# A change to a kernel

A Trainium2 kernel in raw Bass. Each change is traced through the code before it is run; then its result is given, and at the end why.

## The inputs

From the reference program:

~~~python
D_MODEL = 1024
BATCH = 1
SEQ = 512
DEPTH = 1
N_META = 16
GLA_HEADS = 4
GLA_DK = 128
GLA_DV = 256
GLA_RANK = 16
GLA_TAU = 16.0
CHUNK = 64
QK_W = GLA_HEADS * GLA_DK
V_W = GLA_HEADS * GLA_DV
CONV_WIDTH = 31
CONV_CH = D_MODEL
N_GROUPS = 8
EXPERTS_PER_GROUP = 8
N_EXPERTS = N_GROUPS * EXPERTS_PER_GROUP
TOP_K = 2
D_EXPERT = 512
MOE_BLOCK = 128
EPS = 1e-6
IN_SPLITS = [QK_W, QK_W, V_W, V_W, GLA_RANK, 2 * CONV_CH, 2 * D_MODEL]
D_IN = int(sum(IN_SPLITS))
IN_OFFSETS = [int(o) for o in np.cumsum(IN_SPLITS)[:-1]]
kernel_name = "gla_conformer_conv_hier_moe_block"
_drawn_inputs = setup_inputs
def setup_inputs(seed: int = 0) -> dict:
    key = jax.random.key(seed)
    ks = jax.random.split(key, 24)
    f32 = jnp.float32
    nrm = lambda k, shape, s: jax.random.normal(k, shape, f32) * s
    Dp = DEPTH
    return {
        "x": nrm(ks[0], (BATCH, SEQ, D_MODEL), 1.0),
        "meta": nrm(ks[1], (N_META, D_MODEL), 1.0),
        "norm1_g": 1.0 + nrm(ks[2], (Dp, D_MODEL), 0.02),
        "w_in": nrm(ks[3], (Dp, D_MODEL, D_IN), D_MODEL ** -0.5),
        "w_decay_up": nrm(ks[4], (Dp, GLA_RANK, QK_W), GLA_RANK ** -0.5),
        "b_decay": nrm(ks[5], (Dp, QK_W), 0.1),
        "gla_norm_g": 1.0 + nrm(ks[6], (Dp, V_W), 0.02),
        "conv_w": nrm(ks[7], (Dp, CONV_WIDTH, CONV_CH), CONV_WIDTH ** -0.5),
        "conv_b": nrm(ks[8], (Dp, CONV_CH), 0.02),
        "conv_ln_g": 1.0 + nrm(ks[9], (Dp, CONV_CH), 0.02),
        "conv_ln_b": nrm(ks[10], (Dp, CONV_CH), 0.02),
        "w_pw2": nrm(ks[11], (Dp, CONV_CH, D_MODEL), CONV_CH ** -0.5),
        "b_gate": nrm(ks[12], (Dp, 2 * D_MODEL), 0.02),
        "w_out": nrm(ks[13], (Dp, D_MODEL, D_MODEL), D_MODEL ** -0.5),
        "norm2_g": 1.0 + nrm(ks[14], (Dp, D_MODEL), 0.02),
        "w_router_group": nrm(ks[15], (Dp, D_MODEL, N_GROUPS), D_MODEL ** -0.5),
        "b_router_group": nrm(ks[16], (Dp, N_GROUPS), 0.01),
        "w_router_expert": nrm(ks[17], (Dp, D_MODEL, N_EXPERTS), D_MODEL ** -0.5),
        "b_router_expert": nrm(ks[18], (Dp, N_EXPERTS), 0.01),
        "w_exp_gate": nrm(ks[19], (Dp, N_EXPERTS, D_MODEL, D_EXPERT), D_MODEL ** -0.5),
        "w_exp_up": nrm(ks[20], (Dp, N_EXPERTS, D_MODEL, D_EXPERT), D_MODEL ** -0.5),
        "w_exp_down": nrm(ks[21], (Dp, N_EXPERTS, D_EXPERT, D_MODEL), D_EXPERT ** -0.5),
        "final_norm_g": 1.0 + nrm(ks[22], (D_MODEL,), 0.02),
    }
def setup_inputs(seed=0):
    import zlib
    import numpy as np
    out = dict(_drawn_inputs(seed))
    spreads = {}
    factors = {'gla_norm_g': 3.537,
     'conv_b': 2.725,
     'conv_ln_g': 3.01,
     'conv_ln_b': 3.46,
     'b_gate': 4.933,
     'norm2_g': 2.843,
     'b_router_group': 3.911,
     'b_router_expert': 3.723,
     'final_norm_g': 2.827}
    for name, (base, spread) in spreads.items():
        noise = np.random.default_rng([zlib.crc32(name.encode()), seed]).standard_normal(out[name].shape)
        drawn = base * np.exp(spread * noise) if base else spread * noise
        out[name] = __import__('jax').numpy.asarray(drawn.astype(out[name].dtype))
    for name, factor in factors.items():
        out[name] = (out[name] * factor).astype(out[name].dtype)
    return out
~~~

## The kernel

This version passes the check below. Parts that the changes do not touch are left out, as marked.

~~~python
import numpy as np
import concourse.bass as bass
from concourse import mybir
from contextlib import ExitStack
FP = mybir.dt.float32
I32 = mybir.dt.int32
U8 = mybir.dt.uint8
P = 128
D = 1024
KT = D // P
T = 512
META = 16
L = T + META
HALF = L // 2
NT = T // P
H, DK, DV = 4, 128, 256
TAPS = 31
EPS = 1e-6
TAU = 16.0
NG, EPG = 8, 8
NE = NG * EPG
DE = 512
CAP = 64
NX = T * 2 // CAP - 1
NBLK = NE + NX + 1
LEVELS = [64, 32, 16, 8, 4, 2, 1]
Q0, K0, V0, OG0, DL0, GV0, GG0, GA0, GB0 = 0, 512, 1024, 2048, 3072, 3088, 4112, 5136, 6160
R_N1, R_GLA, R_CB, R_LG, R_LB, R_BG, R_BD, R_END = 0, 8, 16, 24, 32, 40, 56, 60
def program(nc, x, meta, norm1_g, w_in, w_decay_up, b_decay, gla_norm_g, conv_w, conv_b, conv_ln_g,
            conv_ln_b, w_pw2, b_gate, w_out, norm2_g, w_rg, b_rg, w_re, b_re, w_eg, w_eu, w_ed,
            final_g, out):
    ALU = mybir.AluOpType
    ACT = mybir.ActivationFunctionType
    AX = mybir.AxisListType
    ctx = ExitStack()
    with ctx:
        sems = {}
        def sem(name):
            if name not in sems:
                sems[name] = ctx.enter_context(nc.semaphore(name))
            return sems[name]
        cst_i = ctx.enter_context(nc.sbuf_tensor("cst_i", [P, 2, P], I32))
        masks = ctx.enter_context(nc.sbuf_tensor("masks", [P, 8, P], U8))
        idx_pair = ctx.enter_context(nc.sbuf_tensor("idx_pair", [P, NBLK // 2], I32))
        idx_over = ctx.enter_context(nc.sbuf_tensor("idx_over", [CAP, 16], I32))
        idx_now = ctx.enter_context(nc.sbuf_tensor("idx_now", [P, 1], I32))
        pos_i = ctx.enter_context(nc.sbuf_tensor("pos_i", [P, 2, NT], I32))
        over_e = ctx.enter_context(nc.sbuf_tensor("over_e", [P, 17], I32))
        ARENA = 52000
        arena = ctx.enter_context(nc.sbuf_tensor("arena", [P, ARENA], FP))
        PS = ctx.enter_context(nc.psum_tensor("PS", [P, 8, 512], FP))
        y_d = nc.dram_tensor("y_rows", (NBLK * CAP, D), FP).ap()
        hn2_d = nc.dram_tensor("hn2_rows", (T, D), FP).ap()
        top = [0]
        def take(n):
            at = top[0]
            top[0] += n
            assert top[0] <= ARENA, top
            return at
        def view(at, n, pattern=None, parts=P, **kw):
            v = arena[0:parts, at:at + n]
            return v.rearrange(pattern, **kw) if pattern else v
        RING = take(3 * 4096)
        HNT = take(KT * L)
        UB = take(8 * 542)
        CV = take(8 * T)
        QF = take(H * T)
        KF = take(H * L)
        BF = take(H * L)
        VB = take(NT * D)
        VM = take(D)
        GTB = take(8 * T)
        EB = take(6 * 512)
        SC = take(2 * 512)
        SB = take(D)
        QE = take(2 * 512)
        KD = take(512)
        OT = take(D)
        OSQ = take(D)
        RST = take(512)
        TH = take(2 * 512)
        PRM = take(320)
        IDN = take(P)
        ONE = take(P)
        MEAN = take(P)
        LTM = take(P)
        SMALL = take(64)
        NHALF = take(1)
        ELAST = take(4 * 4)
        WDL = take(KT * 16)
        TOKID = take(4)
        IOTA = take(NBLK)
        ring = [view(RING + 4096 * s, 4096, "p (k c) -> p k c", k=KT) for s in range(3)]
        hnT = view(HNT, KT * L, "p (k t) -> p k t", k=KT)
        U = view(UB, 8 * 542, "p (k t) -> p k t", k=8)
        cv = view(CV, 8 * T, "p (k t) -> p k t", k=8)
        Qf = view(QF, H * T, "p (h t) -> p h t", h=H)
        Kf = view(KF, H * L, "p (h t) -> p h t", h=H)
        Bf = view(BF, H * L, "p (h t) -> p h t", h=H)
        V = view(VB, NT * D, "p (c v) -> p c v", c=NT)
        Vm = view(VM, D, parts=META)
        GT = view(GTB, 8 * T, "p (k t) -> p k t", k=8)
        E = [view(EB + 512 * i, 512, "p (h t) -> p h t", h=H) for i in range(6)]
        scT = [view(SC + 512 * i, 512, "p (h t) -> p h t", h=H) for i in range(2)]
        S = view(SB, D, "p (h v) -> p h v", h=H)
        qe = [view(QE + 512 * i, 512, "p (h t) -> p h t", h=H) for i in range(2)]
        kd = view(KD, 512, "p (h t) -> p h t", h=H)
        o_t = view(OT, D, "p (b t) -> p b t", b=8)
        o_sq = view(OSQ, D, "p (b t) -> p b t", b=8)
        rst = view(RST, 512)
        th = [view(TH + 512 * i, 512) for i in range(2)]
        prm = view(PRM, 320)
        ident = view(IDN, P)
        ones = view(ONE, P)
        mean_w = view(MEAN, P)
        before = view(LTM, P)
        ss = view(SMALL, 8)
        rs = view(SMALL + 8, 8)
        nhalf = view(NHALF, 1)
        elast = [view(ELAST + 4 * i, 4, "p (h o) -> p h o", o=1) for i in range(4)]
# ... lines 121 to 128 left out
        glu_t = [view(EB + 528 * i, 528) for i in range(4)]
        wup = view(OT, 512, parts=16)
        dlow = view(OSQ, L, parts=16)
        def cw(t, c):
            return prm[:, 8 * t + c:8 * t + c + 1]
        PB = TAPS * 8
        def par(row, c):
            return prm[:, PB + row + c:PB + row + c + 1]
# ... lines 137 to 145 left out
        rt = [GTB]
        def arr(n, pattern=None, **kw):
            at = rt[0]
            rt[0] += n
            assert rt[0] <= GTB + 8 * T
            return view(at, n, pattern, **kw)
# ... lines 152 to 168 left out
        A = [arr(256, "p (i e) -> p i e", i=NT) for _ in range(2)]
# ... lines 170 to 174 left out
        OR = [arr(256, "p (i r) -> p i r", i=NT) for _ in range(2)]
        AB = [arr(4 * NBLK, "p (i b) -> p i b", i=NT) for _ in range(2)]
# ... lines 177 to 180 left out
        WB = [HNT, RING]
# ... lines 182 to 196 left out
        for c0 in (K0, Q0, V0, V0 + 512, GA0, GA0 + 512, OG0, OG0 + 512, GB0, GB0 + 512):
            chunks.append([(win_c[:, :, c0:c0 + 512], 0, 512)])
        for w in (w_pw2, w_out):
            wv = w.rearrange("(k p) c -> p k c", p=P)
            for j in range(2):
                chunks.append([(wv[:, :, 512 * j:512 * j + 512], 0, 512)])
        C_K, C_Q, C_V, C_GATES, C_PW, C_OUT = 4, 5, 6, 8, 14, 16
        loaded = [0, 0, 0]
        chunk_at = []
        for n, parts in enumerate(chunks):
            loaded[n % 3] += 16 * len(parts)
            chunk_at.append(loaded[n % 3])
        chunk_end = [("pair_done", 4 * n + 4) for n in range(5)] + [("single_done", n) for n in (4, 9, 14)]
        chunk_end += [("single_done", 14 + 4 * n + 4) for n in range(10)]
        def used(eng, n):
            eng.wait_ge(sem(chunk_end[n][0]), chunk_end[n][1])
        tasks = [("kdm", 0), ("Sm", 0)]
        for c in range(NT):
            body = [("lv", c, i) for i in range(7)] + [("diag", c)]
            if c:
                body.insert(2, ("ss", c - 1))
            if c < NT - 1:
                body.append(("kd", c))
            body.append(("o", c))
            if c < NT - 1:
                body.append(("S", c))
            tasks += body
        tasks.append(("ss", NT - 1))
        e_tasks = [t for t in tasks if t[0] in ("kdm", "lv", "kd")]
        s_tasks = [t for t in tasks if t[0] in ("kdm", "lv", "diag", "kd", "ss")]
        a_tasks = [t for t in tasks if t[0] in ("Sm", "o", "S")]
        NSLOT = 24
        slots = [[] for _ in range(NSLOT)]
        left = list(tasks)
        for b in range(3, NSLOT):
            n = 2 if b < 9 else -(-len(left) // (NSLOT - b))
            for _ in range(min(n, len(left))):
                slots[b].append(left.pop(0))
        assert not left
        GA_BLOCKS, OG_BLOCKS = range(0, 8), range(8, 16)
        freed = []
        counts = {"sgl_act": 0, "sgl_dve": 0}
        def use(by):
            counts[by] += 1
            freed.append((by, counts[by]))
        for _ in range(4 + 10 + 8):
            use("sgl_act")
# ... lines 244 to 249 left out
        def linker(eng, name):
            count = [0]
            s = sem(name)
            def link(ins):
                count[0] += 1
                ins.then_inc(s, 1)
                eng.wait_ge(s, count[0])
            return link
# ... lines 258 to 263 left out
            def chunk(n):
                for src, a, b in chunks[n]:
                    sp.dma_start(ring[n % 3][:, :, a:b], src).then_inc(sem(f"chunk_loaded{n % 3}"), 16)
# ... lines 267 to 282 left out
            def expert(buf, e, s):
                ws = bass.ds(e, 1)
                sp.dma_start(wgu[buf][:, :, 0, :], w_eg[ws].rearrange("o (p k) f -> p (o k) f", k=KT)).then_inc(sem("gu_loaded" + s), 16)
                sp.dma_start(wgu[buf][:, :, 1, :], w_eu[ws].rearrange("o (p k) f -> p (o k) f", k=KT)).then_inc(sem("gu_loaded" + s), 16)
            def expert_down(buf, e, s):
                sp.dma_start(wdn[buf], w_ed[bass.ds(e, 1)].rearrange("o (j p) d -> p (o j) d", p=P)).then_inc(sem("dn_loaded" + s), 16)
# ... lines 289 to 317 left out
        def _(pe):
# ... lines 319 to 337 left out
            def next_pair():
                u = pair[0]
                pair[0] += 1
                if u >= 4:
                    pe.wait_ge(sem("pair_free"), u - 3)
                return 2 * (u % 4)
            def proj528(w, cols, rows=P):
                b = next_pair()
                for k in range(KT):
                    for hf in range(2):
                        t = pe.matmul(PS[0:rows, b + hf, 0:HALF], w[:, k, cols], hnT[:, k, HALF * hf:HALF * hf + HALF],
                                      start=(k == 0), stop=(k == KT - 1))
                t.then_inc(sem("pair_done"), 1)
                return t
            def chunk_ready(n):
                pe.wait_ge(sem(f"chunk_loaded{n % 3}"), chunk_at[n])
                return ring[n % 3]
# ... lines 355 to 363 left out
            proj528(wdl, slice(0, 16), rows=16)
            pe.wait_ge(sem("dlow_ready"), 1)
            pe.wait_ge(sem("wup_loaded"), 16)
            for h in range(H):
                b = next_pair()
                for hf in range(2):
                    t = pe.matmul(PS[:, b + hf, 0:HALF], wup[:, P * h:P * h + P], dlow[:, HALF * hf:HALF * hf + HALF],
                                  start=True, stop=True)
                t.then_inc(sem("pair_done"), 1)
            pe.wait_ge(sem("pair_free"), pair[0])
            single = [0]
            def next_single():
                u = single[0]
                single[0] += 1
                if u >= 4:
                    s, n = freed[u - 4]
                    pe.wait_ge(sem(s), n)
                return u % 4
            def proj512(w, c, moving):
                b = next_single()
                for k in range(KT):
                    t = pe.matmul(PS[:, b, :], w[:, k, P * c:P * c + P], moving[:, k, 0:T], start=(k == 0), stop=(k == KT - 1))
                t.then_inc(sem("single_done"), 1)
                return t
            w = chunk_ready(C_Q)
            for h in range(H):
                proj512(w, h, hnT)
            pe.wait_ge(sem("conv_done"), 8)
            for k in range(8):
                t = pe.matmul(PS[:, 6, :], mean_w, cv[:, k, :], start=(k == 0), stop=(k == 7))
            t.then_inc(sem("ln_mean"), 1)
            for j in range(2):
                w = chunk_ready(C_V + j)
                for i in range(NT + 1):
                    rows = P if i < NT else META
                    b = next_single()
                    for k in range(KT):
                        t = pe.matmul(PS[0:rows, b, :], hnT[:, k, P * i:P * i + rows], w[:, k, :], start=(k == 0), stop=(k == KT - 1))
                    t.then_inc(sem("single_done"), 1)
                if j == 0:
                    for k in range(8):
                        pe.wait_ge(sem("ln_sq"), k + 1)
                        t = pe.matmul(PS[:, 7, :], mean_w, th[k % 2], start=(k == 0), stop=(k == 7))
                        t.then_inc(sem("ln_sq_used"), 1)
            n_e, n_s, n_a = [0], [0], [0]
            def attend(t):
                kind, c = t[0], t[1]
                if kind in ("kdm", "lv", "diag", "kd", "ss"):
                    s = n_s[0]
                    n_s[0] += 1
                    bank = 4 + s % 2
                    if s >= 2:
                        pe.wait_ge(sem("score_taken"), s - 1)
                if kind in ("kdm", "lv", "kd"):
                    ei = n_e[0]
                    n_e[0] += 1
                    pe.wait_ge(sem("e_mul"), ei + 1)
                    ev = E[ei % 6]
                if kind == "kdm":
                    for h in range(H):
                        m = pe.transpose(PS[0:META, bank, P * h:P * h + P], ev[:, h, 0:META], ident)
                elif kind == "kd":
                    for h in range(H):
                        m = pe.transpose(PS[:, bank, P * h:P * h + P], ev[:, h, :], ident)
                elif kind == "lv":
                    for h in range(H):
                        m = pe.matmul(PS[:, bank, P * h:P * h + P], ev[:, h, :], ev[:, h, :], start=True, stop=True)
                elif kind == "diag":
                    for h in range(H):
                        m = pe.matmul(PS[:, bank, P * h:P * h + P], Kf[:, h, P * c:P * c + P], Qf[:, h, P * c:P * c + P],
                                      start=True, stop=True)
                elif kind == "ss":
                    pe.wait_ge(sem("o_sq"), c + 1)
                    sq = o_sq.rearrange("p (h b) t -> p h b t", h=H)
                    for vb in range(2):
                        m = pe.matmul(PS[:, bank, :].rearrange("p (h t) -> p h t", h=H), ones, sq[:, :, vb, :], start=(vb == 0), stop=(vb == 1))
                if kind in ("kdm", "lv", "diag", "kd", "ss"):
                    m.then_inc(sem("score_done"), 1)
                    return
                a = n_a[0]
                n_a[0] += 1
                if a >= 1:
                    pe.wait_ge(sem("acc_taken"), a)
                pe.wait_ge(sem("score_taken"), n_s[0])
                if kind == "o":
                    pe.wait_ge(sem("qe_ready"), c + 1)
                    for h in range(H):
                        for vb in range(2):
                            j = 2 * h + vb
                            o = PS[:, 6 + j // 4, P * (j % 4):P * (j % 4) + P]
                            pe.matmul(o, S[:, h, P * vb:P * vb + P], qe[c % 2][:, h, :], start=True, stop=False)
                            m = pe.matmul(o, V[:, c, P * j:P * j + P], scT[c % 2][:, h, :], start=False, stop=True)
                else:
                    rows = META if kind == "Sm" else P
                    vs = Vm if kind == "Sm" else V[:, c, :]
                    for h in range(H):
                        m = pe.matmul(PS[:, 6 + h // 2, DV * (h % 2):DV * (h % 2) + DV], kd[0:rows, h, :], vs[0:rows, DV * h:DV * h + DV],
                                      start=True, stop=True)
                m.then_inc(sem("acc_done"), 1)
            for b in range(NSLOT):
                n = C_GATES + b // 4
                if b % 4 == 0:
                    w = chunk_ready(n)
                proj512(w, b % 4, hnT)
                if b == 3:
                    pe.wait_ge(sem("ln_read"), 2)
                    pe.wait_ge(sem("sgl_act"), 14)
                for t_ in slots[b]:
                    attend(t_)
            pe.wait_ge(sem("u_final"), 8)
            for b in range(8):
                if b % 4 == 0:
                    w = chunk_ready(C_PW + b // 4)
                proj512(w, b % 4, cv)
            pe.wait_ge(sem("mix_ready"), 8)
            for j in range(2):
# ... lines 480 to 514 left out
            def turn_rows():
                xv = xg.rearrange("r (p k) -> r k p", k=KT)
                for k in range(KT):
                    t = pe.transpose(PS[:, k // 4, P * (k % 4):P * (k % 4) + P], xv[:, k, :], ident)
                return t
            def gate_up(buf, col0, bank):
                for k in range(KT):
                    for g in range(2):
                        t = pe.matmul(PS[CAP * g:CAP * g + CAP, bank, :].rearrange("p (a f) -> p a f", a=2),
                                      xT[:, k, col0:col0 + CAP], wgu[buf][:, k, :, 256 * g:256 * g + 256],
                                      start=(k == 0), stop=(k == KT - 1))
                return t
            def turn_h(buf, bank):
                for b in range(2):
                    t = pe.transpose(PS[:, bank, P * b:P * b + P], hS[buf][:, P * b:P * b + P], ident)
                return t
            def down(buf, bank):
                for j in range(4):
                    for g in range(2):
                        t = pe.matmul(PS[CAP * g:CAP * g + CAP, bank, :], hT[buf][:, j % 2, j // 2, :],
                                      wdn[buf][:, j, 512 * g:512 * g + 512], start=(j == 0), stop=(j == 3))
                return t
# ... lines 537 to 576 left out
        def _(act):
# ... lines 578 to 587 left out
            for i in range(NT + 1):
                src = x0[:, i, :] if i < NT else xm
                n = P if i < NT else META
                act.wait_ge(sem(f"x_loaded{i}" if i < NT else "meta_loaded"), 16)
                link(act.activation(junk[0:n, :], src, ACT.Square, accum_out=ss[0:n, i:i + 1]))
                act.nop().then_inc(sem("ss_ready"), 1)
            for i in range(NT + 1):
# ... lines 595 to 597 left out
                if i >= 2:
                    act.wait_ge(sem("xT_done"), i - 1)
                act.activation(xs[i % 2][0:n, :], src, ACT.Copy, scale=rs[0:n, i:i + 1]).then_inc(sem("xs_ready"), 1)
            act.wait_ge(sem("prm_ready"), 1)
            u = 0
            def pair_view(u, rows=P):
                b = 2 * (u % 4)
                return PS[0:rows, b:b + 2, 0:HALF]
            def split(t):
                return t.rearrange("p (a t) -> p a t", a=2)
# ... lines 608 to 622 left out
            link(act.activation(split(dlow), pair_view(u, 16), ACT.Copy))
            act.nop().then_inc(sem("dlow_ready"), 1)
            act.nop().then_inc(sem("pair_free"), 1)
            u += 1
# ... lines 627 to 637 left out
            for h in range(H):
                act.wait_ge(sem("single_done"), s + 1)
                act.activation(Qf[:, h, :], PS[:, s % 4, :], ACT.Copy, scale=float(DK) ** -0.5).then_inc(sem("sgl_act"), 1)
                s += 1
            def values(j):
                nonlocal s
                for i in range(NT + 1):
                    act.wait_ge(sem("single_done"), s + 1)
                    n = P if i < NT else META
                    dst = V[:, i, 512 * j:512 * j + 512] if i < NT else Vm[:, 512 * j:512 * j + 512]
                    act.activation(dst, PS[0:n, s % 4, :], ACT.Copy).then_inc(sem("sgl_act"), 1)
                    s += 1
            for k in range(8):
                act.wait_ge(sem("ln_centred"), k + 1)
                if k >= 2:
                    act.wait_ge(sem("ln_sq_used"), k - 1)
                act.activation(th[k % 2], cv[:, k, :], ACT.Square).then_inc(sem("ln_sq"), 1)
                if k == 1:
                    values(0)
            for k in range(8):
                act.wait_ge(sem("ln_scaled"), k + 1)
                if k >= 2:
                    act.wait_ge(sem("u_final"), k - 1)
                act.activation(th[k % 2], cv[:, k, :], ACT.Tanh, scale=par(R_LG, k), bias=par(R_LB, k)).then_inc(sem("ln_tanh"), 1)
                if k == 1:
                    values(1)
            n_e = 0
            for b in range(NSLOT):
                for t in slots[b]:
                    if t[0] in ("kdm", "lv", "kd"):
                        act.wait_ge(sem("e_sub"), n_e + 1)
                        ev = E[n_e % 6]
                        if t[0] == "kdm":
                            ev = ev[:, :, 0:META]
                        act.activation(ev, ev, ACT.Exp, scale=1.0 / TAU).then_inc(sem("e_exp"), 1)
                        n_e += 1
                    if t[0] == "lv" and t[2] == 0:
                        c = t[1]
                        if c == 0:
                            act.wait_ge(sem("over_zeroed"), 16 * ((NBLK - NE) * CAP // P))
                        if c >= 2:
                            act.wait_ge(sem("acc_done"), a_tasks.index(("o", c - 2)) + 1)
                        act.activation(elast[c], Bf[:, :, P * c + P - 1:P * c + P], ACT.Exp, scale=1.0 / TAU)
                        act.activation(qe[c % 2], Bf[:, :, P * c:P * c + P], ACT.Exp, scale=1.0 / TAU).then_inc(sem("qe_exp"), 1)
                act.wait_ge(sem("single_done"), s + 1)
                bank = PS[:, s % 4, :]
                s += 1
                if b in GA_BLOCKS:
                    act.activation(GT[:, b, :], bank, ACT.Tanh, scale=0.5, bias=par(R_BG, b)).then_inc(sem("sgl_act"), 1)
                elif b in OG_BLOCKS:
                    k = b - 8
                    if k >= 2:
                        act.wait_ge(sem("sgl_dve"), k - 1)
                    else:
                        act.wait_ge(sem("u_final"), 8)
                    act.activation(th[k % 2], bank, ACT.Tanh, scale=0.5).then_inc(sem("og_tanh"), 1)
                else:
                    if b == 16:
                        act.wait_ge(sem("conv_done"), 8)
                    act.activation(U[:, b - 16, 0:T], bank, ACT.Tanh, scale=0.5, bias=par(R_BG, 8 + b - 16)).then_inc(sem("sgl_act"), 1)
            for i in range(NT):
                act.wait_ge(sem("h_ready"), i + 1)
# ... lines 700 to 703 left out
                act.wait_ge(sem("rs2_ready"), i + 1)
                act.activation(hn2[:, i, :], xr[:, i, :], ACT.Copy, scale=rs[:, i:i + 1]).then_inc(sem("hn2_scaled"), 1)
            act.wait_ge(sem("group_diff"), 1)
            act.activation(eg, eg, ACT.Exp).then_inc(sem("group_exp"), 1)
# ... lines 708 to 750 left out
            for i in range(NT):
# ... lines 752 to 754 left out
                act.wait_ge(sem("rs3_ready"), i + 1)
                act.activation(fin[i], xr[:, i, :], ACT.Copy, scale=rs[:, i:i + 1]).then_inc(sem("fin_scaled"), 1)
        @block.gpsimd
        def _(pool):
            link = linker(pool, "pool_order")
            link(pool.memset(ident, 0.0))
            pool.affine_select(out=ident, in_=ident, compare_op=ALU.not_equal, fill=1.0, base=0,
                               pattern=[[-1, P]], channel_multiplier=1).then_inc(sem("const_ready"), 1)
            pool.memset(ones, 1.0).then_inc(sem("const_ready"), 1)
            pool.memset(mean_w, 1.0 / D).then_inc(sem("const_ready"), 1)
            link(pool.memset(before, 1.0))
            pool.affine_select(out=before, in_=before, compare_op=ALU.is_gt, fill=0.0, base=0,
# ... lines 767 to 769 left out
            pool.iota(iota, pattern=[[1, NBLK]], base=0, channel_multiplier=0, allow_small_or_imprecise_dtypes=True)
            pool.iota(tokid, pattern=[[P, NT]], base=0, channel_multiplier=1, allow_small_or_imprecise_dtypes=True)
            pool.memset(U[:, :, 0:14], 0.0)
            pool.memset(nhalf, -0.5)
# ... lines 774 to 777 left out
            for j in range((NBLK - NE) * CAP // P):
                pool.dma_start(y_d[NE * CAP + P * j:NE * CAP + P * j + P, :], view(QE, D)).then_inc(sem("over_zeroed"), 16)
            def rsqrt(v, wait, n, done, rows=P):
                pool.wait_ge(sem(wait), n)
                pool.tensor_tensor(v, v, nhalf[0:rows, :].to_broadcast([rows, v.shape[-1]]), ALU.pow).then_inc(sem(done), 1)
            for i in range(NT + 1):
                n = P if i < NT else META
                rsqrt(rs[0:n, i:i + 1], "ms_ready", i + 1, "rs_ready", n)
            for c in range(8):
                v, g = glu_t[c % 2], glu_t[2 + c % 2]
                pool.wait_ge(sem("pair_free"), 2 * c + 2)
                link(pool.tensor_tensor(g, g, v, ALU.mult))
                pool.tensor_tensor(U[:, c, 30:542], g[:, 0:T], v[:, 0:T], ALU.add)
                pool.tensor_tensor(U[:, c, 14:30], g[:, T:L], v[:, T:L], ALU.add).then_inc(sem("u_ready"), 1)
            rsqrt(rst, "ln_read", 2, "ln_rstd")
            n_e = 0
            for b in range(NSLOT):
                for t in slots[b]:
                    c = t[1]
                    if t[0] in ("kdm", "lv", "kd"):
                        ev = E[n_e % 6]
                        pool.wait_ge(sem("e_exp"), n_e + 1)
                        if t[0] == "kdm":
                            m = pool.tensor_tensor(ev[:, :, 0:META], ev[:, :, 0:META], Kf[:, :, T:L], ALU.mult)
                        elif t[0] == "kd":
                            m = pool.tensor_tensor(ev, ev, Kf[:, :, P * c:P * c + P], ALU.mult)
                        else:
                            w = LEVELS[t[2]]
                            e4 = ev.rearrange("p h (g a w) -> p h g a w", a=2, w=w)
# ... lines 807 to 811 left out
                        n_e += 1
                    if t[0] == "lv" and t[2] == 0:
                        pool.wait_ge(sem("qe_exp"), c + 1)
                        pool.tensor_tensor(qe[c % 2], qe[c % 2], Qf[:, :, P * c:P * c + P], ALU.mult).then_inc(sem("qe_ready"), 1)
                    if t[0] == "o":
                        pool.wait_ge(sem("acc_taken"), a_tasks.index(t) + 1)
                        if c >= 1:
                            pool.wait_ge(sem("score_done"), s_tasks.index(("ss", c - 1)) + 1)
                        pool.tensor_tensor(o_sq, o_t, o_t, ALU.mult).then_inc(sem("o_sq"), 1)
                    if t[0] == "ss":
                        rsqrt(rst, "score_taken", s_tasks.index(t) + 1, "o_rstd")
                if b in GA_BLOCKS:
                    pool.wait_ge(sem("sgl_act"), 14 + b + 1)
                    pool.tensor_scalar(GT[:, b, :], GT[:, b, :], 1.0, None, ALU.add).then_inc(sem("ga_ready"), 1)
            pool.wait_ge(sem("g2_loaded"), 16)
            for i in range(NT):
                rsqrt(rs[:, i:i + 1], "ms2_ready", i + 1, "rs2_ready")
                pool.wait_ge(sem("hn2_scaled"), i + 1)
                pool.tensor_tensor(hn2[:, i, :], hn2[:, i, :], g2b, ALU.mult).then_inc(sem("hn2_ready"), 1)
                pool.wait_ge(sem("hn2_ready"), i + 1)
                pool.dma_start(hn2_d[P * i:P * i + P, :], hn2[:, i, :]).then_inc(sem("hn2_stored"), 16)
            def gather(nth, first):
                if not first:
                    pool.wait_ge(sem("rows_turned"), nth - 1)
                pool.tensor_copy(idx_now[:, :], idx_pair[:, bass.ds(nth - 1, 1)]).then_inc(sem("idx_now"), 1)
                pool.wait_ge(sem("tables_ready"), 1)
                pool.wait_ge(sem("idx_now"), nth)
                pool.indirect_dma_start(xg, None, hn2_d, bass.IndirectOffsetOnAxis(ap=idx_now[:, 0:1], axis=0)).then_inc(sem("rows_gathered"), 16)
            pool.wait_ge(sem("hn2_stored"), 16 * NT)
            pool.wait_ge(sem("hn2T_done"), NT)
# ... lines 842 to 846 left out
            with pool.If(flag > 0):
                pool.wait_ge(sem("rows_turned"), NE // 2)
                pool.wait_ge(sem("gu_used1"), NE // 2)
                with pool.Fori(0, NX) as i:
# ... lines 851 to 854 left out
                    pool.wait_ge(sem("idx_now_over"), nth)
                    pool.indirect_dma_start(xg[0:CAP, :], None, hn2_d, bass.IndirectOffsetOnAxis(ap=idx_now[0:CAP, 0:1], axis=0)).then_inc(sem("rows_gathered_over"), 16)
            with pool.Else():
                pool.nop()
            pool.wait_ge(sem("y_all"), 1)
            pool.wait_ge(sem("gu_used0"), NE // 2)
            for i in range(NT):
                for k in range(2):
                    pool.indirect_dma_start(yt[2 * i + k], None, y_d, bass.IndirectOffsetOnAxis(ap=pos_i[:, k, i:i + 1], axis=0)).then_inc(sem(f"y_back{2 * i + k}"), 16)
            for i in range(NT):
                rsqrt(rs[:, i:i + 1], "ms3_ready", i + 1, "rs3_ready")
        @block.vector
        def _(dve):
# ... lines 868 to 879 left out
            for i in range(NT + 1):
                n = P if i < NT else META
                dve.wait_ge(sem("ss_ready"), i + 1)
                dve.tensor_scalar(rs[0:n, i:i + 1], ss[0:n, i:i + 1], 1.0 / D, EPS, ALU.mult, ALU.add).then_inc(sem("ms_ready"), 1)
            dve.wait_ge(sem("prm_turned"), 1)
            link(dve.tensor_copy(prm[:, 0:PB + R_END], PS[:, 7, 0:PB + R_END]))
# ... lines 886 to 902 left out
            for c in range(8):
                dve.wait_ge(sem("u_ready"), c + 1)
                link(dve.tensor_scalar(cv[:, c, :], U[:, c, 0:T], cw(0, c), par(R_CB, c), ALU.mult, ALU.add))
                for t in range(1, TAPS):
                    m = dve.scalar_tensor_tensor(out=cv[:, c, :], in0=U[:, c, t:t + T], scalar=cw(t, c), in1=cv[:, c, :],
                                                 op0=ALU.mult, op1=ALU.add)
                    if t < TAPS - 1:
                        link(m)
                m.then_inc(sem("conv_done"), 1)
            for h in range(H):
                dve.wait_ge(sem("decay_logs"), h + 1)
# ... lines 914 to 916 left out
                for c in range(NT + 1):
                    a, n = P * c, P if c < NT else META
                    m = dve.tensor_tensor_scan(Bf[:, h, a:a + n], ones[:, 0:n], Bf[:, h, a:a + n], 0.0, ALU.mult, ALU.add)
            link(m)
            dve.wait_ge(sem("ln_mean"), 1)
            for k in range(8):
                m = dve.tensor_tensor(cv[:, k, :], cv[:, k, :], PS[:, 6, :], ALU.subtract)
                m.then_inc(sem("ln_centred"), 1)
            dve.nop().then_inc(sem("ln_read"), 1)
            dve.wait_ge(sem("ln_sq_used"), 8)
            dve.tensor_scalar(rst, PS[:, 7, :], EPS, None, ALU.add).then_inc(sem("ln_read"), 1)
            dve.wait_ge(sem("ln_rstd"), 1)
            for k in range(8):
                dve.tensor_tensor(cv[:, k, :], cv[:, k, :], rst, ALU.mult).then_inc(sem("ln_scaled"), 1)
            for k in range(8):
                dve.wait_ge(sem("ln_tanh"), k + 1)
                link(dve.tensor_scalar(cv[:, k, :], cv[:, k, :], par(R_LG, k), par(R_LB, k), ALU.mult, ALU.add))
                dve.scalar_tensor_tensor(out=cv[:, k, :], in0=th[k % 2], scalar=1.0, in1=cv[:, k, :],
                                         op0=ALU.add, op1=ALU.mult).then_inc(sem("u_final"), 1)
            n_e, n_s, n_a = [0], [0], [0]
            def differences(t):
                c = t[1]
                ei = n_e[0]
                n_e[0] += 1
                if ei >= 6:
                    dve.wait_ge(sem("score_done"), s_tasks.index(e_tasks[ei - 6]) + 1)
                ev = E[ei % 6]
                if t[0] in ("kdm", "kd"):
                    a, n = (T, META) if t[0] == "kdm" else (P * c, P)
                    m = dve.tensor_tensor(ev[:, :, 0:n], Bf[:, :, a + n - 1:a + n].to_broadcast([P, H, n]), Bf[:, :, a:a + n], ALU.subtract)
                else:
                    w = LEVELS[t[2]]
                    e4 = ev.rearrange("p h (g a w) -> p h g a w", a=2, w=w)
                    b4 = Bf[:, :, P * c:P * c + P].rearrange("p h (g a w) -> p h g a w", a=2, w=w)
                    ref = b4[:, :, :, 0, w - 1:w].to_broadcast([P, H, 64 // w, w])
                    dve.tensor_tensor(e4[:, :, :, 0, :], ref, b4[:, :, :, 0, :], ALU.subtract)
                    m = dve.tensor_tensor(e4[:, :, :, 1, :], b4[:, :, :, 1, :], ref, ALU.subtract)
                m.then_inc(sem("e_sub"), 1)
            def take(t):
                kind, c = t[0], t[1]
                if kind in ("kdm", "lv", "diag", "kd", "ss"):
                    s = n_s[0]
                    n_s[0] += 1
                    bank = PS[:, 4 + s % 2, :].rearrange("p (h t) -> p h t", h=H)
                    dve.wait_ge(sem("score_done"), s + 1)
                    if kind in ("lv", "diag"):
                        lv = t[2] if kind == "lv" else 7
                        mk = masks[:, lv, :].rearrange("p (o t) -> p o t", o=1).broadcast_to([P, H, P])
                        if lv == 0 and c >= 2:
                            dve.wait_ge(sem("acc_done"), a_tasks.index(("o", c - 2)) + 1)
                        dve.copy_predicated(scT[c % 2], mk, bank).then_inc(sem("score_taken"), 1)
                        dve.wait_ge(sem("score_taken"), s + 1)
                    elif kind == "ss":
                        dve.tensor_scalar(rst, PS[:, 4 + s % 2, :], 1.0 / DV, EPS, ALU.mult, ALU.add).then_inc(sem("score_taken"), 1)
                        dve.wait_ge(sem("o_rstd"), c + 1)
                        o4 = o_t.rearrange("p (h b) t -> p h b t", h=H)
                        r4 = rst.rearrange("p (h o t) -> p h o t", h=H, o=1).broadcast_to([P, H, 2, P])
                        link(dve.tensor_tensor(o4, o4, r4, ALU.mult))
                        g = prm[:, PB + R_GLA:PB + R_GLA + 8].rearrange("p (k o) -> p k o", o=1).to_broadcast([P, 8, P])
                        link(dve.tensor_tensor(o_t, o_t, g, ALU.mult))
                        gt = GT[:, :, P * c:P * c + P]
                        dve.wait_ge(sem("ga_ready"), 8)
                        m = dve.tensor_tensor(gt, gt, o_t, ALU.mult)
                        link(m)
                        if c == NT - 1:
                            dve.nop().then_inc(sem("attention_done"), 1)
                    else:
                        rows = META if kind == "kdm" else P
                        if kind == "kd" and c >= 0:
                            dve.wait_ge(sem("acc_done"), a_tasks.index(("S", c - 1) if c else ("Sm", 0)) + 1)
                        dve.tensor_copy(kd[0:rows], bank[0:rows]).then_inc(sem("score_taken"), 1)
                    return
                a = n_a[0]
                n_a[0] += 1
                dve.wait_ge(sem("acc_done"), a + 1)
                pair = PS[:, 6:8, :]
                if kind == "o":
                    m = dve.tensor_copy(o_t.rearrange("p (a b) t -> p a (b t)", a=2), pair)
                elif kind == "Sm":
                    m = dve.tensor_copy(S.rearrange("p (a h) v -> p a (h v)", a=2), pair)
                else:
                    for h in range(H):
                        m = dve.scalar_tensor_tensor(out=S[:, h, :], in0=S[:, h, :], scalar=elast[c][:, h, :],
                                                     in1=PS[:, 6 + h // 2, DV * (h % 2):DV * (h % 2) + DV], op0=ALU.mult, op1=ALU.add)
                m.then_inc(sem("acc_taken"), 1)
                dve.wait_ge(sem("acc_taken"), a + 1)
# ... lines 1003 to 1043 left out
            def rms(i, a, b):
                dve.wait_ge(sem(a), i + 1)
                dve.tensor_scalar(rs[:, i:i + 1], ss[:, i:i + 1], 1.0 / D, EPS, ALU.mult, ALU.add).then_inc(sem(b), 1)
            for i in range(NT):
                rms(i, "ss2_ready", "ms2_ready")
# ... lines 1049 to 1056 left out
            def tt(o, a, b, op):
                link(dve.tensor_tensor(o, a, b, op))
            def red(o, a, op=ALU.add):
                link(dve.tensor_reduce(o, a, AX.X, op))
            def b3(v, n):
                return v.rearrange("p (i o) -> p i o", o=1).to_broadcast([P, NT, n])
            def over_i(v, n):
                return v.rearrange("p (o n) -> p o n", o=1).broadcast_to([P, NT, n])
# ... lines 1065 to 1067 left out
            def first_max(one, vals, mx):
                red(mx, vals, ALU.max)
                tt(one, vals, b3(mx, 8), ALU.is_equal)
                tt(tb, one, over_i(desc8, 8), ALU.mult)
                red(m4[7], tb, ALU.max)
                tt(one, tb, b3(m4[7], 8), ALU.is_equal)
# ... lines 1074 to 1155 left out
            def pair(i, first):
                dve.wait_ge(sem("rows_turned"), i + 1)
                if not first:
                    dve.wait_ge(sem("gu_used1"), i)
                dve.tensor_copy(xT.rearrange("p (a k) t -> p a (k t)", a=2), PS[:, 0:2, :]).then_inc(sem("xT_ready"), 1)
                for e in range(2):
                    half_swiglu(i, e, str(e), first)
# ... lines 1163 to 1186 left out
def kernel(**inputs):
# ... lines 1188 to 1203 left out
    aps = {n: nc.dram_tensor(n, v.shape, mybir.dt.from_np(v.dtype), kind="ExternalInput").ap() for n, v in data.items()}
    o = nc.dram_tensor("out", (T, D), FP, kind="ExternalOutput").ap()
# ... lines 1206 to 1209 left out
~~~

## The check

Each version is built for the chip and then run in the instruction-level simulator with its race detector on. The run must end, and the outputs must be finite and agree with the reference within bounds. A version can fail by a data race, a semaphore race, a deadlock, NaN or inf, wrong values, a read of memory that it has not written, or a refusal by the build. The simulator fills memory that was never written with NaN and refuses most reads of bytes that still belong to an earlier tile.

## Change 1, to the kernel above

~~~diff
--- before.py
+++ after.py
@@ -107,7 +107,9 @@
         kd = view(KD, 512, "p (h t) -> p h t", h=H)
         o_t = view(OT, D, "p (b t) -> p b t", b=8)
         o_sq = view(OSQ, D, "p (b t) -> p b t", b=8)
-        rst = view(RST, 512)
+        conv_sum = view(OT + 512, 512)
+        sq_sum = view(KD, 512)
+        diag4 = view(RST, 512, "p (h t) -> p h t", h=H)
         th = [view(TH + 512 * i, 512) for i in range(2)]
         prm = view(PRM, 320)
         ident = view(IDN, P)
@@ -215,15 +217,16 @@
             body = [("lv", c, i) for i in range(7)] + [("diag", c)]
             if c:
                 body.insert(2, ("ss", c - 1))
+                body.insert(5, ("bc", c - 1))
             if c < NT - 1:
                 body.append(("kd", c))
             body.append(("o", c))
             if c < NT - 1:
                 body.append(("S", c))
             tasks += body
-        tasks.append(("ss", NT - 1))
+        tasks += [("ss", NT - 1), ("bc", NT - 1)]
         e_tasks = [t for t in tasks if t[0] in ("kdm", "lv", "kd")]
-        s_tasks = [t for t in tasks if t[0] in ("kdm", "lv", "diag", "kd", "ss")]
+        s_tasks = [t for t in tasks if t[0] in ("kdm", "lv", "diag", "kd", "ss", "bc")]
         a_tasks = [t for t in tasks if t[0] in ("Sm", "o", "S")]
         NSLOT = 24
         slots = [[] for _ in range(NSLOT)]
@@ -388,10 +391,8 @@
             w = chunk_ready(C_Q)
             for h in range(H):
                 proj512(w, h, hnT)
-            pe.wait_ge(sem("conv_done"), 8)
-            for k in range(8):
-                t = pe.matmul(PS[:, 6, :], mean_w, cv[:, k, :], start=(k == 0), stop=(k == 7))
-            t.then_inc(sem("ln_mean"), 1)
+            pe.wait_ge(sem("conv_summed"), 8)
+            pe.matmul(PS[:, 6, :], mean_w, conv_sum, start=True, stop=True).then_inc(sem("ln_mean"), 1)
             for j in range(2):
                 w = chunk_ready(C_V + j)
                 for i in range(NT + 1):
@@ -401,14 +402,16 @@
                         t = pe.matmul(PS[0:rows, b, :], hnT[:, k, P * i:P * i + rows], w[:, k, :], start=(k == 0), stop=(k == KT - 1))
                     t.then_inc(sem("single_done"), 1)
                 if j == 0:
-                    for k in range(8):
-                        pe.wait_ge(sem("ln_sq"), k + 1)
-                        t = pe.matmul(PS[:, 7, :], mean_w, th[k % 2], start=(k == 0), stop=(k == 7))
-                        t.then_inc(sem("ln_sq_used"), 1)
+                    pe.wait_ge(sem("ln_sq_used"), 8)
+                    for i in range(NT):
+                        t = pe.matmul(PS[:, 7, i:i + 1], sq_sum[:, P * i:P * i + P], mean_w[:, 0:1], start=True, stop=True)
+                    t.then_inc(sem("ln_var"), 1)
+            pe.wait_ge(sem("ln_diag"), 1)
+            pe.matmul(PS[:, 7, :], ones, view(RST, 512), start=True, stop=True).then_inc(sem("ln_spread"), 1)
             n_e, n_s, n_a = [0], [0], [0]
             def attend(t):
                 kind, c = t[0], t[1]
-                if kind in ("kdm", "lv", "diag", "kd", "ss"):
+                if kind in ("kdm", "lv", "diag", "kd", "ss", "bc"):
                     s = n_s[0]
                     n_s[0] += 1
                     bank = 4 + s % 2
@@ -434,10 +437,12 @@
                                       start=True, stop=True)
                 elif kind == "ss":
                     pe.wait_ge(sem("o_sq"), c + 1)
-                    sq = o_sq.rearrange("p (h b) t -> p h b t", h=H)
-                    for vb in range(2):
-                        m = pe.matmul(PS[:, bank, :].rearrange("p (h t) -> p h t", h=H), ones, sq[:, :, vb, :], start=(vb == 0), stop=(vb == 1))
-                if kind in ("kdm", "lv", "diag", "kd", "ss"):
+                    for j in range(8):
+                        m = pe.matmul(PS[:, bank, j // 2:j // 2 + 1], o_sq[:, j, :], ones[:, 0:1], start=(j % 2 == 0), stop=(j % 2 == 1))
+                elif kind == "bc":
+                    pe.wait_ge(sem("o_diag"), c + 1)
+                    m = pe.matmul(PS[:, bank, :], ones, view(RST, 512), start=True, stop=True)
+                if kind in ("kdm", "lv", "diag", "kd", "ss", "bc"):
                     m.then_inc(sem("score_done"), 1)
                     return
                 a = n_a[0]
@@ -466,7 +471,7 @@
                     w = chunk_ready(n)
                 proj512(w, b % 4, hnT)
                 if b == 3:
-                    pe.wait_ge(sem("ln_read"), 2)
+                    pe.wait_ge(sem("ln_scaled"), 8)
                     pe.wait_ge(sem("sgl_act"), 14)
                 for t_ in slots[b]:
                     attend(t_)
@@ -654,13 +659,12 @@
                 act.activation(th[k % 2], cv[:, k, :], ACT.Square).then_inc(sem("ln_sq"), 1)
                 if k == 1:
                     values(0)
+            values(1)
             for k in range(8):
                 act.wait_ge(sem("ln_scaled"), k + 1)
                 if k >= 2:
                     act.wait_ge(sem("u_final"), k - 1)
                 act.activation(th[k % 2], cv[:, k, :], ACT.Tanh, scale=par(R_LG, k), bias=par(R_LB, k)).then_inc(sem("ln_tanh"), 1)
-                if k == 1:
-                    values(1)
             n_e = 0
             for b in range(NSLOT):
                 for t in slots[b]:
@@ -789,7 +793,20 @@
                 link(pool.tensor_tensor(g, g, v, ALU.mult))
                 pool.tensor_tensor(U[:, c, 30:542], g[:, 0:T], v[:, 0:T], ALU.add)
                 pool.tensor_tensor(U[:, c, 14:30], g[:, T:L], v[:, T:L], ALU.add).then_inc(sem("u_ready"), 1)
-            rsqrt(rst, "ln_read", 2, "ln_rstd")
+            pool.wait_ge(sem("dlow_ready"), 1)
+            for k in range(8):
+                pool.wait_ge(sem("conv_done"), k + 1)
+                if k:
+                    pool.wait_ge(sem("conv_summed"), k)
+                m = pool.tensor_tensor(conv_sum, conv_sum, cv[:, k, :], ALU.add) if k else pool.tensor_copy(conv_sum, cv[:, 0, :])
+                m.then_inc(sem("conv_summed"), 1)
+            for k in range(8):
+                pool.wait_ge(sem("ln_sq"), k + 1)
+                if k:
+                    pool.wait_ge(sem("ln_sq_used"), k)
+                m = pool.tensor_tensor(sq_sum, sq_sum, th[k % 2], ALU.add) if k else pool.tensor_copy(sq_sum, th[0])
+                m.then_inc(sem("ln_sq_used"), 1)
+            rsqrt(rs[:, 0:NT], "ln_read", 2, "ln_rstd")
             n_e = 0
             for b in range(NSLOT):
                 for t in slots[b]:
@@ -819,7 +836,7 @@
                             pool.wait_ge(sem("score_done"), s_tasks.index(("ss", c - 1)) + 1)
                         pool.tensor_tensor(o_sq, o_t, o_t, ALU.mult).then_inc(sem("o_sq"), 1)
                     if t[0] == "ss":
-                        rsqrt(rst, "score_taken", s_tasks.index(t) + 1, "o_rstd")
+                        rsqrt(rs[:, 0:H], "score_taken", s_tasks.index(t) + 1, "o_rstd")
                 if b in GA_BLOCKS:
                     pool.wait_ge(sem("sgl_act"), 14 + b + 1)
                     pool.tensor_scalar(GT[:, b, :], GT[:, b, :], 1.0, None, ALU.add).then_inc(sem("ga_ready"), 1)
@@ -923,11 +940,17 @@
                 m = dve.tensor_tensor(cv[:, k, :], cv[:, k, :], PS[:, 6, :], ALU.subtract)
                 m.then_inc(sem("ln_centred"), 1)
             dve.nop().then_inc(sem("ln_read"), 1)
-            dve.wait_ge(sem("ln_sq_used"), 8)
-            dve.tensor_scalar(rst, PS[:, 7, :], EPS, None, ALU.add).then_inc(sem("ln_read"), 1)
-            dve.wait_ge(sem("ln_rstd"), 1)
+            dve.wait_ge(sem("ln_var"), 1)
+            dve.tensor_scalar(rs[:, 0:NT], PS[:, 7, 0:NT], EPS, None, ALU.add).then_inc(sem("ln_read"), 1)
+            def diagonals(wait, n, done):
+                dve.wait_ge(sem(wait), n)
+                i4 = ident.rearrange("p (o t) -> p o t", o=1).broadcast_to([P, 4, P])
+                r4 = rs[:, 0:4].rearrange("p (h o) -> p h o", o=1).to_broadcast([P, 4, P])
+                dve.tensor_tensor(diag4, i4, r4, ALU.mult).then_inc(sem(done), 1)
+            diagonals("ln_rstd", 1, "ln_diag")
+            dve.wait_ge(sem("ln_spread"), 1)
             for k in range(8):
-                dve.tensor_tensor(cv[:, k, :], cv[:, k, :], rst, ALU.mult).then_inc(sem("ln_scaled"), 1)
+                dve.tensor_tensor(cv[:, k, :], cv[:, k, :], PS[:, 7, :], ALU.mult).then_inc(sem("ln_scaled"), 1)
             for k in range(8):
                 dve.wait_ge(sem("ln_tanh"), k + 1)
                 link(dve.tensor_scalar(cv[:, k, :], cv[:, k, :], par(R_LG, k), par(R_LB, k), ALU.mult, ALU.add))
@@ -954,7 +977,7 @@
                 m.then_inc(sem("e_sub"), 1)
             def take(t):
                 kind, c = t[0], t[1]
-                if kind in ("kdm", "lv", "diag", "kd", "ss"):
+                if kind in ("kdm", "lv", "diag", "kd", "ss", "bc"):
                     s = n_s[0]
                     n_s[0] += 1
                     bank = PS[:, 4 + s % 2, :].rearrange("p (h t) -> p h t", h=H)
@@ -967,11 +990,13 @@
                         dve.copy_predicated(scT[c % 2], mk, bank).then_inc(sem("score_taken"), 1)
                         dve.wait_ge(sem("score_taken"), s + 1)
                     elif kind == "ss":
-                        dve.tensor_scalar(rst, PS[:, 4 + s % 2, :], 1.0 / DV, EPS, ALU.mult, ALU.add).then_inc(sem("score_taken"), 1)
-                        dve.wait_ge(sem("o_rstd"), c + 1)
+                        dve.tensor_scalar(rs[:, 0:H], PS[:, 4 + s % 2, 0:H], 1.0 / DV, EPS, ALU.mult, ALU.add).then_inc(sem("score_taken"), 1)
+                        diagonals("o_rstd", c + 1, "o_diag")
+                    elif kind == "bc":
                         o4 = o_t.rearrange("p (h b) t -> p h b t", h=H)
-                        r4 = rst.rearrange("p (h o t) -> p h o t", h=H, o=1).broadcast_to([P, H, 2, P])
-                        link(dve.tensor_tensor(o4, o4, r4, ALU.mult))
+                        r4 = PS[:, 4 + s % 2, :].rearrange("p (h o t) -> p h o t", h=H, o=1).broadcast_to([P, H, 2, P])
+                        dve.tensor_tensor(o4, o4, r4, ALU.mult).then_inc(sem("score_taken"), 1)
+                        dve.wait_ge(sem("score_taken"), s + 1)
                         g = prm[:, PB + R_GLA:PB + R_GLA + 8].rearrange("p (k o) -> p k o", o=1).to_broadcast([P, 8, P])
                         link(dve.tensor_tensor(o_t, o_t, g, ALU.mult))
                         gt = GT[:, :, P * c:P * c + P]
~~~

### Trace

**Step 1. Hunks in order.**
- Views: `rst` goes. `conv_sum` is OT+512..1023, `sq_sum` is KD, `diag4` is RST as [P,4,128].
- Tasks: `("bc", c-1)` is inserted at body index 5 and also ends the list; `s_tasks` includes it.
- PE, mean: one matmul on `conv_sum` after `conv_summed` 8, bank 6.
- PE, variance: four N=1 matmuls into bank 7, `ln_var`; then `ln_diag`, a spread matmul into bank 7, `ln_spread`.
- PE `attend`: `ss` makes eight N=1 matmuls; `bc` multiplies `ones` by RST.
- PE at b == 3: waits `ln_scaled` 8.
- ACT: `values(1)` moves before the tanh loop.
- Pool: sums into `conv_sum` and `sq_sum`; `rsqrt` on `rs[:, 0:4]`, both places.
- DVE: `diagonals`, scaling from PSUM 7, `take` split into `ss` and `bc`.

**Step 2. Shapes and arithmetic.** For variance, `sq_sum[:, P*i:P*i+P]` is stationary [128,128] and `mean_w[:, 0:1]` moving, so PS[m,7,i] is the mean square of token 128i+m. `diag4[p,h,t] = ident[p,t]*rs[p,h]`, and `ones` summed over p gives rs[t,h] in column 128h+t on every partition, matching cv's token order. In `ss`, `o_sq[:, j, :]` with j = 2h+vb has value index on partitions and tokens free; column j//2 sums blocks 2h and 2h+1. The layouts agree with `o4` and `(h o t)`.

**Step 3. Accumulation flags in `ss`.** Does start at j=2 damage column 0? The Trainium skill (PSUM) states that a first matmul clears bits across the bank, not data. Pair 0,1 has finished by then, since matmuls complete in program order. Each pair opens and closes before the next. The four variance matmuls each start and stop alone, so nothing accumulates over a cleared bit.

**Step 4. Mean chain.** Pool k=0 waits `conv_done` 1 and copies; k=1 waits `conv_done` 2 and `conv_summed` 1; k=7 waits 8 and 7, giving 8. PE waits 8. DVE rewrites cv only after `ln_mean`, so Pool's reads of cv are finished. `wup` covers OT+0..511 only; `dlow` is in OSQ. Later `o_t` writes by DVE follow its `ln_mean` wait. Pool has already issued every `u_ready` increment, so DVE convolution cannot wait on the new loop.

**Step 5. Squares chain.** ACT k=0,1 fill th[0], th[1]; k=2 waits `ln_sq_used` 1, which Pool gives after reading th[0]; k=7 waits 6. Pool adds with its own wait at each k. PE waits 8 and then reads KD. The zeroing DMAs read QE, exactly 1024 columns, stopping at KD. The first write of `kd` is later on DVE, behind `ln_var`.

**Step 6. Could the values block the tanh path?** PE issues Q as u=0..3, values 0 as u=4..8, values 1 as u=9..13. Value u=8 needs `sgl_act` 5, from the first item of `values(0)` at k==1. PE then waits `ln_sq_used` 8; ACT continues k=2..7 without PE. Next u=9 needs 6 and u=13 needs 10, the latter from the first item of moved `values(1)`. PE then reaches `ln_diag`. Had ACT waited `ln_scaled` first, PE's `ln_spread` would have depended on it; the moved line removes that cycle.

**Step 7. Bank 7 and `rs`.** DVE waits `ln_var`, writes `rs[:, 0:4]`, raises `ln_read` to 2; Pool powers it, `ln_rstd`; DVE writes `diag4`, `ln_diag`; PE overwrites bank 7; DVE waits `ln_spread`. Writer and reader alternate behind waits. At b == 3 PE waits `ln_scaled` 8 before `Sm` uses banks 6 and 7, covering the new bank 7 reads. Once PE has issued the spread matmul, that wait needs no further ACT work, as the scaling loop is DVE alone. Earlier ACT reads of `rs` for `xs` precede `xs_ready`, PE's transposes and hence `ln_var`. `ident` on DVE: Pool built it with `const_ready`, and DVE has waited `prm_turned`; the PE wait for the constant is left out, though PE's transposes use `ident`.

**Step 8. Task order.** For c=1 the body is lv0, lv1, ss0, lv2, lv3, bc0, lv4... There are 2+11+13+13+11+2 = 52 tasks. Slots 3..8 take 12, leaving 40 for 15 slots, at most 3 each. `bc0`, index 18, falls in slot 11, and `ga_ready` 8 comes by slot 7.

**Step 9. Does `bc` close a cycle?** Suppose ss0 is score number s. PE issues lv2 as s+1; lv3 as s+2 waits `score_taken` s+1, which ss0's DVE copy gives. `bc0` waits `o_diag` 1. DVE raises it after `o_rstd` 1, from Pool's rsqrt after lv0 and lv1, needing nothing from PE beyond ss0. The DVE driver loop is left out, so its look-ahead is unseen; `differences` needs `score_done` of the task six exponentials back, and its index is recomputed from the new `s_tasks`. With slots of three, two slots of look-ahead reach no task of the current slot.

**Step 10. Reuse during attention.** Score banks: PE waits `score_taken` s-1, and `bc` increments only on the multiply that read PSUM. DVE waits `score_taken` s+1 before rereading `o_t`. `diag4` rewritten by ss1: DVE already waited `score_done` for bc0. `rs` rewritten by ss1: Pool's rsqrt finished before `o_rstd` 1. `o_t` is altered only after PE's ss, which waited `o_sq`, so Pool has read it. `bc(c-1)` precedes `o(c)`, and bc3 ends the list before `attention_done`. Pool's overwrite of `o_sq` waits the ss score.

**Step 11. Operands.** Each DVE operation has at most one PSUM tensor; Pool touches SBUF only; N=1 fp32 outputs are 4-byte aligned. SBUF does not grow. Any use of `rst` in omitted lines cannot be judged.

**Step 12. Weighing.** No fault was found. The riskiest new access is PE's overwrite of bank 7 by the spread matmul and its reuse by `Sm`; `pe.wait_ge(sem("ln_diag"), 1)` and `pe.wait_ge(sem("ln_scaled"), 8)` close it. Remaining doubt lies in the unseen DVE loop and in rounding near the router. A pass is forecast.

Verdict before the run: it passes the check (chance of passing: 85 in 100).

### Result

The version passed the check.

## Why change 1 passed

A near version deadlocked:

~~~text
DeadlockException: Deadlock detected!
simulate(): machine quiescent with 71 timeline(s) still parked — deadlock:
  core 0 I-2014: parked on SemWait { wait: SyncWait { sync_type: semaphore, id: 149, ant_name: Some("ln_scaled"), wait_mode: sem_ge_imm, wait_value: Some(1), wait_reg: None }, receive_overhead_ns: 8 }
  core 0 I-2481: parked on SemWait { wait: SyncWait { sync_type: semaphore, id: 144, ant_name: Some("sgl_act"), wait_mode: sem_ge_imm, wait_value: Some(15), wait_reg: None }, receive_overhead_ns: 35 }
[cut]
~~~

From that version to this one:

~~~diff
--- before.py
+++ after.py
@@ -108,5 +108,4 @@
         o_t = view(OT, D, "p (b t) -> p b t", b=8)
         o_sq = view(OSQ, D, "p (b t) -> p b t", b=8)
-        rst = view(RST, 512)
         conv_sum = view(OT + 512, 512)
         sq_sum = view(KD, 512)
@@ -661,4 +660,5 @@
                 if k == 1:
                     values(0)
+            values(1)
             for k in range(8):
                 act.wait_ge(sem("ln_scaled"), k + 1)
@@ -666,6 +666,4 @@
                     act.wait_ge(sem("u_final"), k - 1)
                 act.activation(th[k % 2], cv[:, k, :], ACT.Tanh, scale=par(R_LG, k), bias=par(R_LB, k)).then_inc(sem("ln_tanh"), 1)
-                if k == 1:
-                    values(1)
             n_e = 0
             for b in range(NSLOT):
~~~

The easiest break is the order on ACT. PE numbers its single banks in issue order: Q takes u=0..3, `values(0)` drains u=4..8, `values(1)` drains u=9..13. PE may start u=13 only at `sgl_act` 10. Q and `values(0)` supply 9, and the tenth comes from the first copy of `values(1)`.

In the near version `values(1)` ran at `k == 1` inside the tanh loop, behind `act.wait_ge(sem("ln_scaled"), k + 1)`. `ln_scaled` now needs DVE to pass `ln_spread`, and PE raises `ln_spread` only after all of u=9..13. So PE waits for ACT, ACT for DVE, and DVE for PE. The message fits: one wait is parked on `ln_scaled` value 1, the first tanh trip, likely ACT's. The wait on `sgl_act` 15 is likely Pool's, in the `GA_BLOCKS` branch at b=0, a consequence of the stall. The PE wait is not printed in the cut message.

Placing `values(1)` before the loop lets ACT drain the banks first, so PE reaches `ln_spread`. The starting kernel tolerated the old place because its `ln_scaled` needed only PE work from `j == 0` (`ln_sq_used` 8), followed by DVE and Pool. The deciding rule comes from the code: each engine's waits block everything behind them in its own stream.

On a chip. No chip run of this version is shown, and a pass in the simulator leaves that open.

The trace in hindsight. The forecast was right. Step 6 decided it: it counted u=13 against `sgl_act` 10 and stated that waiting on `ln_scaled` first would have closed a cycle with `ln_spread`, which the near run bears out. The last step nevertheless named the bank 7 overwrite as the riskiest access. Step 9 rested on a left-out DVE driver loop and a guess at its look-ahead, and step 7 leaned on an unprinted PE wait for `ident`. The pass settles, for the simulator, the doubts about that loop, router rounding and any leftover use of `rst`.

To carry over. When a change makes a semaphore depend on an extra matmul placed later in the PE stream, recount which bank releases PE needs before that matmul, and check that the engine giving those releases does not first wait on that semaphore.
